# A change to a kernel

A Trainium2 kernel in raw Bass. Each change is traced through the code before it is run; then its result is given, and at the end why.

## The inputs

From the reference program:

~~~python
D_MODEL = 2048
BATCH = 1
SEQ = 256
DEPTH = 2
N_MIXERS = 2
HEAD_DIM = 64
N_HEADS = D_MODEL // HEAD_DIM
SWA_KV_HEADS = 8
SWA_GROUP = N_HEADS // SWA_KV_HEADS
WINDOW = 128
BLOCK = 128
ROPE_THETA = 500000.0
ROT_DIM = HEAD_DIM // 4
D_FF = int(math.ceil((8 * D_MODEL / 3) / 256) * 256)
N_SWA = (DEPTH + 1) // 2
N_FOX = DEPTH // 2
RMS_EPS = 1e-6
kernel_name = "hybrid_swa_sink_fox_swiglu_sandwich"
_drawn_inputs = setup_inputs
def setup_inputs(seed: int = 0) -> dict:
    key = jax.random.key(seed)
    ks = jax.random.split(key, 10)
    f32 = jnp.float32
    x = jax.random.normal(ks[0], (BATCH, SEQ, D_MODEL), f32)
    positions = jnp.broadcast_to(jnp.arange(SEQ, dtype=jnp.int32), (BATCH, SEQ)).astype(jnp.int32)
    norm_gains = 1.0 + 0.05 * jax.random.normal(ks[1], (DEPTH, 4, D_MODEL), f32)
    swa_in_dim = (N_HEADS + 2 * SWA_KV_HEADS) * HEAD_DIM
    swa_w_in = jax.random.normal(ks[2], (N_SWA, D_MODEL, swa_in_dim), f32) * D_MODEL ** -0.5
    swa_sinks = 0.5 * jax.random.normal(ks[3], (N_SWA, N_HEADS), f32)
    swa_w_out = jax.random.normal(ks[4], (N_SWA, N_HEADS * HEAD_DIM, D_MODEL), f32) * (N_HEADS * HEAD_DIM) ** -0.5
    fox_in_dim = 3 * N_HEADS * HEAD_DIM + N_HEADS
    fox_w_in = jax.random.normal(ks[5], (N_FOX, D_MODEL, fox_in_dim), f32) * D_MODEL ** -0.5
    fox_b_f = 2.0 + 0.5 * jax.random.normal(ks[6], (N_FOX, N_HEADS), f32)
    fox_w_out = jax.random.normal(ks[7], (N_FOX, N_HEADS * HEAD_DIM, D_MODEL), f32) * (N_HEADS * HEAD_DIM) ** -0.5
    ffn_w_gate_up = jax.random.normal(ks[8], (DEPTH, D_MODEL, 2 * D_FF), f32) * D_MODEL ** -0.5
    ffn_w_down = jax.random.normal(ks[9], (DEPTH, D_FF, D_MODEL), f32) * D_FF ** -0.5
    return {"x": x, "positions": positions, "norm_gains": norm_gains,
            "swa_w_in": swa_w_in, "swa_sinks": swa_sinks, "swa_w_out": swa_w_out,
            "fox_w_in": fox_w_in, "fox_b_f": fox_b_f, "fox_w_out": fox_w_out,
            "ffn_w_gate_up": ffn_w_gate_up, "ffn_w_down": ffn_w_down}
def setup_inputs(seed=0):
    import zlib
    import numpy as np
    out = dict(_drawn_inputs(seed))
    spreads = {}
    factors = {}
    for name, (base, spread) in spreads.items():
        noise = np.random.default_rng([zlib.crc32(name.encode()), seed]).standard_normal(out[name].shape)
        drawn = base * np.exp(spread * noise) if base else spread * noise
        out[name] = __import__('jax').numpy.asarray(drawn.astype(out[name].dtype))
    for name, factor in factors.items():
        out[name] = (out[name] * factor).astype(out[name].dtype)
    return out
~~~

## The kernel

This version passes the check below. Parts that the changes do not touch are left out, as marked.

~~~python
from contextlib import ExitStack
import concourse.bass as bass
import numpy as np
from concourse import mybir
from concourse.alu_op_type import AluOpType as ALU
F32 = mybir.dt.float32
F32R = mybir.dt.float32r
I32 = mybir.dt.int32
ACT = mybir.ActivationFunctionType
AX = mybir.AxisListType
P = 128
D = 2048
SEQ = 256
NT = SEQ // P
KT = D // P
CH = 512
NC_D = D // CH
DH = 64
NH = D // DH
GH = CH // DH
NG = NH // GH
# ... lines 22 to 25 left out
HALF = ROT // 2
# ... lines 27 to 32 left out
UT = 16
STEPS = NT * UT
RING = 24
STAGE = 8
PAIR = 2
# ... lines 38 to 41 left out
FOX_UNITS = 3 * NG
U_SWA = 0
U_SWA_OUT = U_SWA + SWA_UNITS
U_FFN = [U_SWA_OUT + NC_D, 0]
U_FOX = U_FFN[0] + 3 * FG
U_FOX_OUT = U_FOX + FOX_UNITS
U_FFN[1] = U_FOX_OUT + NC_D
U_END = U_FFN[1] + 3 * FG
STD = dict(scores={6: (0, 1), 22: (2, 3)},
           maxima={6: (0, 1), 8: (2, 3), 22: (4, 5), 24: (6, 7)},
           exps={7: 0, 8: 1, 10: 2, 11: 3, 23: 4, 24: 5, 26: 6, 27: 7},
           scaled={9: 0, 13: 1, 25: 2, 29: 3},
           turned={14: 0, 16: 1, 18: 2, 20: 3, 30: 4, 31: 5, 33: 6, 35: 7},
           pv={22: (0, 1), 38: (2, 3)}, out={23: 0, 39: 1})
LAST = dict(scores={6: (0, 1), 24: (2,), 31: (3,)},
            maxima={6: (0, 1), 8: (2, 3), 24: (4, 5), 31: (6, 7)},
            exps={7: 0, 8: 1, 10: 2, 11: 3, 25: 4, 26: 5, 32: 6, 33: 7},
# ... lines 59 to 64 stand in the diff
X0_REST_STEPS = {1: (24, 26, 28, 30), 2: (27, 29, 31, 32), 3: (24, 26, 28, 30)}
# ... lines 66 to 82 stand in the diff
OUT_TILES = [(c, j) for c, t, j in OUT_STEPS if t == 0 and j < 12] + [(c, j) for c, t, j in OUT_STEPS if t == 0 and j >= 12]
def step_order(s, first=False):
    if first:
        return s // 4 % 2, s // 8 * 4 + s % 4
    return s // UT, s % UT
def transposes_in_order():
    number = {}
    def use(*key):
        number[key] = len(number)
    for u in range(SWA_UNITS + 1):
        if u in (1, 3, 4, 5, 6):
            use("qk", {1: 0}.get(u, u - 1), 1)
# ... lines 95 to 104 stand in the diff
        def sb(name, shape, dt=F32):
            return ctx.enter_context(nc.sbuf_tensor(name, shape, dt))
        def sem(name):
            return ctx.enter_context(nc.semaphore(name))
        ring_hi = sb("ring_hi", [P, RING, CH], F32R)
        ring_lo = sb("ring_lo", [P, RING, CH], F32R)
        stage = sb("stage", [P, STAGE, CH])
# ... lines 112 to 138 left out
        KB = 1024
# ... lines 140 to 142 left out
        def at(name, offset, shape, dt=F32):
            return nc.alloc_sbuf_tensor_at(name, shape, dt, offset=base + offset)
        o_t = at("o_t", 0, [P, KT, SEQ])
        stg = at("stg", 16 * KB, [P, NT, CH])
        v_sb = at("v_sb", 20 * KB, [P, NT, CH])
        k_t = at("k_t", 24 * KB, [P, GH // 2, SEQ])
        q_t = at("q_t", 28 * KB, [P, GH // 2, SEQ])
# ... lines 150 to 155 stand in the diff
        h_lo = at("h_lo", 4 * KB, [P, 4, SEQ], F32R)
        h_sb = at("h_sb", 8 * KB, [P, NT, CH])
        h_t = at("h_t", 12 * KB, [P, 4, SEQ])
        diag = at("diag", 40 * KB, [P, P])
        ssq_end = at("ssq_end", 41 * KB, [P, NC_D + 1])
        fg_raw = at("fg_raw", 0, [P, KT, NH])
        fg_hl = at("fg_hl", 2 * KB, [P, KT, 2, NH], F32R)
# ... lines 163 to 177 left out
        x_loaded = [sem(f"x_loaded{n}") for n in range(NT * NC_D)]
        gains_loaded, pos_loaded, sinks_loaded, bf_loaded, sinks_turned = (
            sem(n) for n in ("gains_loaded", "pos_loaded", "sinks_loaded", "bf_loaded", "sinks_turned"))
        consts_made, gains_tr, gains_made, trig_step, rope_made = (sem(n) for n in ("consts_made", "gains_tr", "gains_made", "trig_step", "rope_made"))
        ident_made, rope_part = sem("ident_made"), sem("rope_part")
        raw_loaded = [sem(f"raw_loaded{k}") for k in range(NSTAGE)]
        hi_ready, lo_ready, tile_used = sem("hi_ready"), sem("lo_ready"), sem("tile_used")
        proj_done, proj_read, roped = sem("proj_done"), sem("proj_read"), sem("roped")
        tr_done, tr_read, qk_turned = sem("tr_done"), sem("tr_read"), sem("qk_turned")
        scored, row_maxed, maxed, exped = sem("scored"), sem("row_maxed"), sem("maxed"), sem("exped")
        pt_done, pt_read, pv_done = sem("pt_done"), sem("pt_read"), sem("pv_done")
        sink_set, den_inverted, normed, o_read = (sem(n) for n in ("sink_set", "den_inverted", "normed", "o_read"))
        ot_hi = [sem(f"ot_hi{t}") for t in range(NT)]
        ot_lo = [sem(f"ot_lo{t}") for t in range(NT)]
        gate_done, gate_read, up_done, hidden = sem("gate_done"), sem("gate_read"), sem("up_done"), sem("hidden")
        ht_done, ht_last, ht_hi, ht_lo = sem("ht_done"), sem("ht_last"), sem("ht_hi"), sem("ht_lo")
        down_done, y_added, y_squared = sem("down_done"), sem("y_added"), sem("y_squared")
        gb_loaded, post_sum, post_mean, post_rstd = sem("gb_loaded"), sem("post_sum"), sem("post_mean"), sem("post_rstd")
        y_gained, x_new = sem("y_gained"), sem("x_new")
        x_sum = sem("x_sum")
        x_squared, pre_mean, pre_rstd = sem("x_squared"), sem("pre_mean"), sem("pre_rstd")
        xt_done, xt_hi, xt_lo = sem("xt_done"), sem("xt_hi"), sem("xt_lo")
        fg_loaded, fg_hi_made, fg_lo_made, fg_done = sem("fg_loaded"), sem("fg_hi_made"), sem("fg_lo_made"), sem("fg_done")
        zt_read, z_done, z_summed = sem("zt_read"), sem("z_done"), sem("z_summed")
# ... lines 202 to 209 stand in the diff
            n_out, kp = out_chunk(u), pr
            if n_out is not None and n_out < 2:
                n_out, j = OUT_TILES[UT * n_out + PAIR * pr]
                kp = j // PAIR
            if u < U_SWA_OUT:
                c = u - U_SWA
                return cols(swa_w_in[0], D + CH * c if c < 2 else CH * (c - 2))
# ... lines 217 to 221 left out
            if u < U_FOX or u >= U_FFN[1]:
                layer = 0 if u < U_FOX else 1
                g, part = divmod(u - U_FFN[layer], 3)
                g = g + i
                if part < 2:
                    return cols(ffn_w_gate_up[layer], g * CH + part * D_FF)
                n, k = divmod(pr, 2)
                return ffn_w_down[layer][bass.ds(g * CH + k * PAIR * P, PAIR * P), n * CH:(n + 1) * CH].rearrange(
# ... lines 230 to 236 stand in the diff
            in_halves = min(max(turn - U_SWA_OUT * UT // STAGE, 0), NC_D * UT // STAGE)
            return 16 * (turn + in_halves)
        def gain_row(u):
            if u < U_SWA_OUT:
                return 0
            if U_FOX <= u < U_FOX_OUT:
# ... lines 243 to 247 left out
        def mixer_unit(u):
            return u - U_SWA if u < U_FFN[0] else SWA_UNITS + NC_D + u - U_FOX
        def wait_stg_turned(eng, u, i, t):
            if u <= U_FOX:
                if u > 0:
                    eng.wait_ge(tr_done, TR[("qk", 5 if u == U_FOX else 0 if u == 2 else u - 1, t)] + 1)
# ... lines 254 to 262 stand in the diff
            return slice(n * CH, (n + 1) * CH)
        def half(h):
            first = (NC_D - 1) * CH + h * CH // 2
            return slice(first, first + CH // 2)
# ... lines 267 to 281 left out
        def ffn_part(u):
            for layer in range(2):
                if U_FFN[layer] <= u < U_FFN[layer] + 3 * FG:
                    return (layer, *divmod(u - U_FFN[layer], 3))
            return None
# ... lines 287 to 303 stand in the diff
            if u == 1:
                return main[2 + t]
            return bank[3 + t] if out_chunk(u) == 1 else main[t]
        def turn_bank(u, t):
            return bank[4] if (u, t) == (0, 1) else pt_ps
        def columns(t, sink=False):
            first = t * (P + 1)
            return slice(first, first + (t + 1) * P + sink)
        def outputs_read(G, half):
            return 2 * (G - G // NG) + half
        def head_outputs(kp, t):
            if kp // 2 == NG - 1:
                return o_ps[:, :].rearrange("p (k m) -> p k m", k=2)[:, :, tok(t)]
# ... lines 317 to 338 stand in the diff
            if U_FOX_OUT <= u < U_FFN[1]:
                return u - U_FOX_OUT
            return None
# ... lines 342 to 347 left out
        def wait_transposed(eng, layer, g, i, t):
            if turned_on_pe(g, t):
                eng.wait_ge(ht_last, layer + 1)
            else:
                eng.wait_ge(ht_done, 2 * (layer * FG + g) - layer + t + 1 + 2 * i)
        def wait_swept(eng, u, i, t, n=0):
            ffn = ffn_part(u)
            if t == 1 and out_chunk(u) == 0:
                eng.wait_ge(tile_used, UT * u + 28)
            elif t == 1:
                eng.wait_ge(tile_used, UT * u + (4 * (n + 1) if ffn and ffn[2] == 2 else UT) + LT * i)
            elif ffn is None:
                eng.wait_ge(proj_done, mixer_unit(u) + 1 + LOOP_UNITS * i)
            elif ffn[2] < 2:
                eng.wait_ge((gate_done, up_done)[ffn[2]], ffn[0] * FG + ffn[1] + 1 + i)
            else:
                eng.wait_ge(down_done, NC_D * (ffn[0] * FG + ffn[1]) + n + 1 + NC_D * i)
# ... lines 365 to 370 left out
        pt_before, qk_before = {}, {}
# ... lines 372 to 381 left out
        def _(sp):
            def load_x(t, q):
                sp.dma_start(x_sb[:, t, col(q)], x[0, tok(t), col(q)]).then_inc(x_loaded[2 * q + t], 16)
            def unit(u, i):
                for pr in range(UT // PAIR):
                    if u == 0 and pr != 1:
                        load_x(pr % 2, pr // 2)
                    pair = u * (UT // PAIR) + pr
                    slot = pair % NSTAGE
                    if pair >= NSTAGE:
                        sp.wait_ge(raw_loaded[slot], 16)
                        sp.wait_ge(lo_ready, PAIR * (pair - NSTAGE + 1) + LT * i)
                    to = stage[:, slot * PAIR:(slot + 1) * PAIR, :]
                    if U_SWA_OUT <= u < U_FFN[0]:
                        for a, rows in enumerate(weights(u, i, pr)):
                            sp.dma_start(to[DH * a:DH * (a + 1)], rows).then_inc(raw_loaded[slot], 16)
# ... lines 398 to 416 left out
        def _(act):
            act.dma_start(gains_in[:, :], norm_gains.rearrange("l g (k p) -> (l g k) p", p=P)).then_inc(gains_loaded, 16)
            def round_tile(u, i, j):
                n = u * UT + j
                pair = n // PAIR
                if j % PAIR == 0:
                    act.wait_ge(raw_loaded[pair % NSTAGE], loads_before(pair) + 16 * LT // STAGE * i)
# ... lines 424 to 443 left out
            def read_projection(u, i, t):
                wait_swept(act, u, i, t)
                n = out_chunk(u)
                if n is not None:
                    ps = out_bank(u, t)
                    nc.scalar.activation(y_sb[:, t, col(n)], ps[:, :], ACT.Identity)
                    nc.scalar.activation(ps[:, :], ps[:, :], ACT.Square,
                                         accum_out=ssq[:, t, n:n + 1]).then_inc(proj_read, 1)
# ... lines 452 to 458 stand in the diff
                    wait_stg_turned(act, u, i, t)
                    dst = stg[:, t, :]
                src = out_bank(u, t)[:, :]
                if 0 < u < U_FOX and not is_v(u):
                    dst = dst.rearrange("p (h a d) -> p a h d", a=2, d=DH)
                    src = src.rearrange("p (a h d) -> p a h d", a=2, d=DH)
                nc.scalar.activation(dst, src, ACT.Identity, scale=pre_r[:, t:t + 1]).then_inc(proj_read, 1)
            def exponentials(G, i, j):
                n = GH * G + j
                act.wait_ge(maxed, n + 1 + GH * i)
                sink = G < NG
                if sink:
                    act.wait_ge(sink_set, HP * G + j // 2 + 1)
                b = j % 4
                for t in range(NT):
                    cols = columns(t, sink)
                    last = nc.scalar.activation(prob[:, b, cols], prob[:, b, cols], ACT.Exp, bias=neg_mx[:, j, t:t + 1],
# ... lines 476 to 482 stand in the diff
                first = 4 * (G % NG) + 2 * g4 + 4 * i
                nc.scalar.activation(o_t[:, bass.ds(first, 2), :], o_ps[:, :].rearrange("p (k m) -> p k m", k=2),
                                     ACT.Identity).then_inc(o_read, 1)
            def o_heads(layer, kp, t):
                G, g4 = divmod(kp, 2)
                if G == NG - 1:
                    act.wait_ge(pv_done, 2 * (NG * layer + G) + g4 + 1)
                else:
                    act.wait_ge(o_read, outputs_read(NG * layer + G, g4) + 1)
                wait_swept(act, (U_SWA_OUT, U_FOX_OUT)[layer] - 1, 0, t)
                nc.scalar.activation(a_hi[:, 2 * kp:2 * kp + 2, tok(t)], head_outputs(kp, t), ACT.Identity).then_inc(ot_hi[t], 1)
            def forget_gate(s):
# ... lines 495 to 499 left out
                if s == FG_STEPS["exp"]:
# ... lines 501 to 503 left out
                    nc.scalar.activation(fz[:, 3], fz[:, 2], ACT.Ln, bias=1.0).then_inc(fz_act, 1)
            def unit(u, i):
                ffn = ffn_part(u)
                for s in range(STEPS):
# ... lines 508 to 510 left out
                        read_projection(0, i, s // 10)
                    if u + 1 in (U_SWA_OUT, U_FOX_OUT) and s in EARLY_O:
                        o_heads(0 if u < U_FOX else 1, EARLY_O[s], 0)
# ... lines 514 to 520 stand in the diff
                            if n == 1 and s == 28:
                                read_projection(u, i, 0)
                        elif u > 0 and s == (30 if u == 1 else 16):
                            read_projection(u, i, 0)
                        if U_FOX <= u <= U_FOX + 1:
                            forget_gate(s + STEPS * (u - U_FOX))
# ... lines 527 to 533 left out
                    if ffn:
                        layer, g, part = ffn
# ... lines 536 to 595 left out
        def _(dve):
            def rest_tile(u, i, j):
# ... lines 598 to 600 left out
                src, hi, lo = stage[:, n % STAGE, :], ring_hi[:, n % RING, :].bitcast(F32), ring_lo[:, n % RING, :]
                if row is None:
                    nc.vector.tensor_tensor(lo, src, hi, ALU.subtract).then_inc(lo_ready, 1)
# ... lines 604 to 606 left out
            def x_rests(b, t, q):
                n, ps = x_part(b, t, q)
                dve.wait_ge(xt_hi, n + 1)
                hi = a_hi[:, 4 * q:4 * q + 4, tok(t)].bitcast(F32)
                nc.vector.tensor_tensor(a_lo[:, 4 * q:4 * q + 4, tok(t)], ps[:, :].rearrange("p (k m) -> p k m", k=4),
                                        hi, ALU.subtract).then_inc(xt_lo, 1)
            def x_mean(b, t):
# ... lines 614 to 619 left out
                nc.vector.tensor_scalar(pre_ms[:, t:t + 1], xsq[:, t:t + 1], 1.0 / D, EPS, ALU.mult, ALU.add).then_inc(pre_mean, 1)
            def y_mean(b, t):
                if b % 2:
                    dve.wait_ge(proj_read, 2 * mixer_unit((U_FFN[0] if b == 1 else U_FFN[1]) - 1) + t + 1)
# ... lines 624 to 628 left out
                nc.vector.tensor_scalar(post_ms[:, t:t + 1], post_ms[:, t:t + 1], 1.0 / D, EPS, ALU.mult, ALU.add).then_inc(post_mean, 1)
            def y_gain(b, t, q):
                dve.wait_ge(gb_loaded, 16 * b)
                if b % 2:
                    dve.wait_ge(proj_read, 2 * mixer_unit((U_FFN[0] if b == 1 else U_FFN[1]) - NC_D + q) + t + 1)
# ... lines 634 to 642 left out
            def read_transposed(u, i, t):
                n = TR[("qk", u, t)]
                dve.wait_ge(tr_done, n + 1 + TR_LOOP * i)
                dst = k_t if u == 0 else q_t
                nc.vector.tensor_copy(dst[:, :, tok(t)], turn_bank(u, t)[:, :].rearrange("p (k m) -> p k m", k=GH // 2)).then_inc(tr_read, 1)
            def turn_keys(u, i, a):
                if a == 0:
                    dve.wait_ge(proj_read, 2 * mixer_unit(u) + 2 + 6 * i)
                for b in range(P // Q):
                    src = stg[Q * a:Q * (a + 1), :, :].rearrange("p t (k b j) -> p t k b j", k=4, j=Q)[:, :, :, b, :]
                    dst = k_t[Q * b:Q * (b + 1), :, :].rearrange("p k (t a i) -> p t k a i", t=NT, i=Q)[:, :, :, a, :]
                    last = nc.vector.transpose(dst, src)
                if a == P // Q - 1:
                    last.then_inc(qk_turned, 1)
            def turn_queries(u, i, half):
                if half == 0:
                    dve.wait_ge(proj_read, 2 * mixer_unit(u) + 1 + 6 * i)
                for a in (2 * half, 2 * half + 1):
                    for b in range(P // Q):
                        src = stg[Q * a:Q * (a + 1), 0, :].rearrange("p (k b j) -> p k b j", k=4, j=Q)[:, :, b, :]
# ... lines 663 to 668 stand in the diff
                dve.wait_ge(scored, n + 1 + GH * i)
                b = j % 4
                if G < NG:
                    if n >= 4:
                        dve.wait_ge(pt_done, n - 3)
                    init = sinks[:, GH * G + 4 * a + m:GH * G + 4 * a + m + 1]
                    add = mask[:, :, :].rearrange("p a b -> p (a b)")
                else:
                    dve.wait_ge(biased, n - GH * NG + 1 + GH * i)
# ... lines 678 to 680 left out
                for t, (lo, hi) in enumerate(((0, P), (P, 3 * P))):
                    dst = prob[:, b, columns(t)]
# ... lines 683 to 685 left out
                last.then_inc(row_maxed, 1)
                dve.wait_ge(row_maxed, n + 1 + GH * i)
                nc.vector.tensor_scalar(neg_mx[:, j, :], row_mx[:, j, :], -1.0, None, ALU.mult).then_inc(maxed, 1)
            def normalise(G, i, m):
                dve.wait_ge(exped, GH * G + 2 * m + 2 + GH * i)
                pair = slice(2 * m, 2 * m + 2)
                nc.vector.reciprocal(rden[:, pair, :], den[:, pair, :]).then_inc(den_inverted, 1)
                dve.wait_ge(den_inverted, HP * G + m + 1 + HP * i)
                for a in range(2):
# ... lines 695 to 698 left out
                    last.then_inc(normed, 1)
            def o_rests(layer, kp, t):
                dve.wait_ge(ot_hi[t], 8 * layer + kp + 1)
                if kp // 2 == NG - 1 and t == 0:
                    dve.wait_ge(ot_hi[1], 8 * layer + kp + 1)
                nc.vector.tensor_tensor(a_lo[:, 2 * kp:2 * kp + 2, tok(t)], head_outputs(kp, t),
                                        a_hi[:, 2 * kp:2 * kp + 2, tok(t)].bitcast(F32), ALU.subtract).then_inc(ot_lo[t], 1)
            def forget_gate(s):
# ... lines 707 to 712 left out
                if s == FG_STEPS["copy"]:
                    dve.wait_ge(fg_done, 1)
                    nc.vector.tensor_copy(z_t[:, :], gate_ps[0][0:2 * NH, 0:SEQ]).then_inc(zt_read, 1)
# ... lines 716 to 733 left out
            def read_cumulated():
                dve.wait_ge(cum_done, 1)
                dve.wait_ge(z_done, 1)
                nc.vector.tensor_scalar(cum_t[:, :], gate_ps[0][0:NH, 0:SEQ], -1.0 / SCALE, None, ALU.mult).then_inc(cum_made, 1)
            def unit(u, i):
                ffn = ffn_part(u)
                for s in range(STEPS):
# ... lines 741 to 758 left out
                    if u - 1 in ENDS:
# ... lines 760 to 767 left out
                        if s in X_REST_STEPS[b]:
                            x_rests(b, 1, X_REST_STEPS[b].index(s))
                        if s in (18, 27):
                            x_mean(b, s // 27)
                    if ffn is None:
                        for v, t in qk_copied(u, s):
                            read_transposed(v, i, t)
# ... lines 775 to 787 stand in the diff
                        if s + STEPS * (u - U_FOX) == FG_STEPS["read"]:
                            read_cumulated()
                    for G, when, at_step in groups(u, s):
                        for j in when["maxima"].get(at_step, ()):
# ... lines 792 to 797 stand in the diff
                        if (part, s) in ((1, 17), (2, 1)):
                            t = 0 if part == 1 else 1
                            dve.wait_ge(gate_read, 2 * f + t + 1 + 2 * i)
                            wait_swept(dve, u if part == 1 else u - 1, i, t)
# ... lines 802 to 827 left out
            def add_y(u, f, i, g, k):
                t, n = divmod(k, NC_D)
                wait_swept(dve, u, i, t, n)
                dst = y_sb[:, t, col(n)]
                if u == U_END - 1 and k == 2 * NC_D - 1:
                    dve.wait_ge(y_added, 8 * (f - 1) + k + 1)
                    for h in range(2):
                        dst = y_sb[:, t, half(h)]
                        nc.vector.tensor_tensor(dst, main[n][:, h * CH // 2:(h + 1) * CH // 2], dst, ALU.add).then_inc(y_added, 1)
                    return
                if g == 0:
                    nc.vector.tensor_copy(dst, main[n][:, :]).then_inc(y_added, 1)
                else:
                    dve.wait_ge(y_added, 8 * (f - 1) + k + 1 + 8 * i)
                    nc.vector.tensor_tensor(dst, main[n][:, :], dst, ALU.add).then_inc(y_added, 1)
# ... lines 843 to 883 left out
            for h in range(2):
                part = slice(h * HALF, (h + 1) * HALF)
# ... lines 886 to 891 left out
            nc.vector.tensor_copy(sinks_p[:, :].rearrange("p (g m a) -> p g m a", g=NG, a=2),
                                  sinks[:, :].rearrange("p (g a m) -> p g m a", g=NG, a=2)).then_inc(sinks_turned, 1)
# ... lines 894 to 907 left out
        def _(pool):
# ... lines 909 to 929 left out
            def rstd(src, dst, t, meaned, count, done):
                pool.wait_ge(meaned, count)
                nc.gpsimd.tensor_tensor(dst[:, t:t + 1], src[:, t:t + 1], half_pow[:, :], ALU.pow).then_inc(done, 1)
            def post(b, t):
                rstd(post_ms, post_r, t, post_mean, 2 * (b - 1) + t + 1, post_rstd)
            def rope(u, t):
                r = max(u - 1, 0)
                pool.wait_ge(proj_read, 2 * u + t + 1)
# ... lines 938 to 951 left out
            def set_sinks(G, m):
                h = GH * G + 2 * m
                if h >= 4:
                    pool.wait_ge(exped, h - 2)
# ... lines 956 to 977 stand in the diff
            for t in range(NT):
                rstd(pre_ms, pre_r, t, pre_mean, t + 1, pre_rstd)
            pool.wait_ge(rope_made, 2)
# ... lines 981 to 990 left out
            for layer in range(2):
                pool.wait_ge(pv_done, 2 * NG * (layer + 1))
                load_gains(2 * layer + 1)
                for b in (2 * layer + 1, 2 * layer + 2):
                    post(b, 0)
                    if b == 2:
                        pool.wait_ge(tile_used, UT * U_FOX)
                        pool.dma_start(fg_raw[:, :, :], fox_w_in[0][:, 3 * D:3 * D + NH].rearrange("(k p) n -> p k n", p=P)).then_inc(fg_loaded, 16)
# ... lines 999 to 1005 left out
                if layer == 0:
                    nc.gpsimd.memset(tri[:, :], 1.0).then_inc(tri_made, 1)
                    pool.wait_ge(tri_made, 1)
                    nc.gpsimd.affine_select(out=tri[:, :], in_=tri[:, :], compare_op=ALU.is_ge, fill=0.0, base=0,
                                            pattern=[[1, P]], channel_multiplier=-1).then_inc(tri_made, 1)
                    pool.wait_ge(cum_made, 1)
# ... lines 1012 to 1023 stand in the diff
                nc.tensor.matmul(dst, hi_a, hi_w, start=start, stop=False)
                nc.tensor.matmul(dst, hi_a, lo_w, start=False, stop=False)
                return nc.tensor.matmul(dst, lo_a, hi_w, start=False, stop=stop)
# ... lines 1027 to 1037 left out
            def free_tr(n, i):
                if n >= 1:
                    pe.wait_ge(tr_read, n + TR_LOOP * i)
            def transpose_qk(u, i, t):
                if u < U_FOX:
                    pe.wait_ge(roped, 2 * max(u - 1, 0) + t + 1)
                else:
                    pe.wait_ge(proj_read, 2 * mixer_unit(u) + t + 1 + 6 * i)
# ... lines 1046 to 1052 stand in the diff
                last.then_inc(tr_done, 1)
            def scores(G, i, m):
                n = GH * G + 2 * m
                if m == 0:
# ... lines 1057 to 1063 stand in the diff
                for lo, hi, keys in ((0, P, P), (P, SEQ, SEQ)):
                    for a in range(2):
                        rows = slice(DH * a, DH * (a + 1))
                        last = nc.tensor.matmul(score_bank(G, 2 * m + a)[:, lo:lo + keys], q_t[rows, m, lo:hi], k_t[rows, b, 0:keys], start=True, stop=True)
                        if lo:
                            last.then_inc(scored, 1)
# ... lines 1070 to 1083 stand in the diff
                elif m % 2 == 0 and n > 0:
# ... lines 1085 to 1099 stand in the diff
                    last = nc.tensor.transpose(xt_ps[t][:, k * P:(k + 1) * P], h_sb[:, t, k * P:(k + 1) * P], ident[:, :])
                last.then_inc(ht_last, 1)
            def forget_gate():
# ... lines 1103 to 1115 left out
            def cumulate():
                pe.wait_ge(fz_dve, 3)
                pe.wait_ge(tri_made, 2)
                dst = gate_ps[0]
                nc.tensor.matmul(dst[0:NH, 0:P], fz[:, 4, 0, :], tri[:, :], start=True, stop=True)
                nc.tensor.matmul(dst[0:NH, P:SEQ], fz[:, 4, 0, :], ones[:, :].to_broadcast([P, P]), start=True, stop=False)
                nc.tensor.matmul(dst[0:NH, P:SEQ], fz[:, 4, 1, :], tri[:, :], start=False, stop=True).then_inc(cum_done, 1)
# ... lines 1123 to 1128 left out
            def accumulator(u, i, t, j):
                ffn = ffn_part(u)
                if ffn is None:
                    m = mixer_unit(u)
                    if j == 0:
                        if u == U_FOX:
# ... lines 1135 to 1141 stand in the diff
                            pe.wait_ge(proj_read, t + 1)
                        elif u > 2:
                            pe.wait_ge(proj_read, 2 * (m - 1) + t + 1 + 6 * i)
                    return out_bank(u, t)
                layer, g, part = ffn
                f = layer * FG + g
                if part < 2:
                    n = 2 * part + t
                    if j == 0:
                        if g > 0:
                            pe.wait_ge(y_added, 8 * (f - 1) + 4 + n + 1 + 8 * i)
                        elif part == 0:
                            pe.wait_ge(proj_read, 2 * mixer_unit(U_FFN[layer] - 1) + t + 1)
# ... lines 1155 to 1164 left out
            def unit(u, i):
                ffn = ffn_part(u)
                down = ffn is not None and ffn[2] == 2
                for s in range(STEPS):
# ... lines 1169 to 1181 left out
                    dst = accumulator(v, i, t, j)
# ... lines 1183 to 1247 left out
~~~

## The check

Each version is built for the chip and then run in the instruction-level simulator with its race detector on. The run must end, and the outputs must be finite and agree with the reference within bounds. A version can fail by a data race, a semaphore race, a deadlock, NaN or inf, wrong values, a read of memory that it has not written, or a refusal by the build. The simulator fills memory that was never written with NaN and refuses most reads of bytes that still belong to an earlier tile. The race detector takes semaphore waits and drains, with what follows from them, as order. Queue order serves between TensorE's matmuls and transposes, except in the row-tile case below; on another engine it does not order a compute instruction's write after an earlier compute instruction's read, whatever the distance. It also counts as data races, when nothing orders them, two engines on one PSUM bank and 32-partition quadrant, reads included; two matmuls from different row tiles of one tiling mode into one bank and quadrant; and two Pool instructions in which different Q7 cores both read or both write the same 16 partitions, the cores being counted from each operand's start partition. A wait on an engine's compute instruction covers its earlier compute instructions. Most reads of SBUF or PSUM bytes last written under another tensor's name are refused, padding included.

## Change 1, to the kernel above

~~~diff
--- before.py
+++ after.py
@@ -59,6 +59,17 @@
             scaled={10: 0, 14: 1, 28: 2, 35: 3},
             turned={15: 0, 17: 1, 19: 2, 21: 3, 31: 4, 33: 5, 38: 6, 40: 7},
             pv={24: (0, 1), 43: (2, 3)}, out={})
+FOX = dict(scores={6: (0, 1), 26: (2, 3)},
+           maxima={6: (0, 1), 12: (2, 3), 26: (4, 5), 32: (6, 7)},
+           exps={7: 0, 8: 1, 13: 2, 14: 3, 27: 4, 28: 5, 33: 6, 34: 7},
+           scaled={11: 0, 17: 1, 31: 2, 37: 3}, turned={},
+           pv={41: (0,), 52: (1,), 61: (2,), 72: (3,)}, out={53: 0, 73: 1})
+FOX_LAST = dict(scores={6: (0, 1), 26: (2, 3)},
+                maxima={6: (0, 1), 8: (2, 3), 26: (4, 5), 28: (6, 7)},
+                exps={7: 0, 8: 1, 10: 2, 11: 3, 27: 4, 28: 5, 30: 6, 31: 7},
+                scaled={9: 0, 13: 1, 29: 2, 33: 3},
+                turned={14: 0, 16: 1, 18: 2, 20: 3, 36: 4, 38: 5, 40: 6, 42: 7},
+                pv={35: (0, 1), 52: (2, 3)}, out={})
 QK_ATTENDED = 22
 HP = GH // 2
 X0_STEPS = {1: (22, 24, 26, 28), 2: (25, 27, 29, 31), 3: (22, 24, 26, 28)}
@@ -66,17 +77,19 @@
 Y_GAIN_STEPS = {2: (23, 28, 30), 4: (23, 27)}
 X_STEPS = {1: (8, 11, 14, 18), 2: (9, 12, 14, 18), 3: (8, 11, 14, 18)}
 X_REST_STEPS = {1: (10, 13, 16, 20), 2: (10, 13, 15, 19), 3: (10, 13, 16, 20)}
-FG_STEPS = dict(split=34, gate=42, copy=44, turn=46, z=48, exp=50, log=52, cumulate=56, read=57)
+FG_STEPS = dict(split=28, gate=36, copy=38, turn=40, z=42, exp=44, log=46, cumulate=50, read=51)
 HIDDEN_TURNED = {(1, 17): (0, 0), (1, 19): (0, 1), (2, 1): (1, 0), (2, 3): (1, 1)}
 HIDDEN_HI = {(1, 25): 0, (2, 5): 1}
 HIDDEN_LO = {(1, 23): 0, (2, 5): 1}
 HIDDEN_LO_LAST = {(1, 23): 0, (2, 9): 1}
 Q = 32
-KEYS_TURNED = {True: (26, 27, 28, 30), False: (3, 7, 11, 15)}
+KEYS_TURNED = (1, 4, 7, 10)
 QUERIES_TURNED = (18, 20)
 EARLY_O = {20 + 2 * kp: kp for kp in range(5)}
 LATE_O = {0: [(0, 1)], 2: [(1, 1)], 4: [(2, 1)], 8: [(3, 1)], 10: [(4, 1)], 12: [(5, 0), (5, 1)],
           26: [(6, 0), (6, 1)], 44: [(7, 0), (7, 1)]}
+LATE_O_FOX = {0: [(0, 1)], 2: [(1, 1)], 4: [(2, 1)], 6: [(3, 1)], 8: [(4, 1)], 10: [(5, 0), (5, 1)],
+              14: [(6, 0), (6, 1)], 27: [(7, 0), (7, 1)]}
 OUT_PHASES = ((0, 0, 0, 10), (0, 1, 0, 10), (0, 0, 10, 12), (0, 1, 10, 12), (1, 0, 0, 12), (1, 1, 0, 12),
               (0, 0, 12, 16), (0, 1, 12, 16), (1, 0, 12, 16), (1, 1, 12, 16))
 OUT_STEPS = [(c, t, j) for c, t, first, end in OUT_PHASES for j in range(first, end)]
@@ -95,10 +108,10 @@
         if u in (0, 2, 3, 4, 5):
             use("qk", u, 0)
     for c in range(NG):
-        use("qk", U_FOX + 3 * c + 2, 1)
+        use("qk", U_FOX + 3 * c + 1, 1)
     return number
 TR = transposes_in_order()
-TR_LOOP = TR[("qk", U_FOX + 8, 1)] - TR[("qk", U_FOX + 5, 1)]
+TR_LOOP = TR[("qk", U_FOX + 7, 1)] - TR[("qk", U_FOX + 4, 1)]
 def build(nc, x, positions, norm_gains, swa_w_in, swa_sinks, swa_w_out,
           fox_w_in, fox_b_f, fox_w_out, ffn_w_gate_up, ffn_w_down, out):
     with ExitStack() as ctx:
@@ -150,6 +163,8 @@
         prob = at("prob", 32 * KB, [P, 4, 3 * P + NT])
         prob_t = at("prob_t", 38 * KB + 256, [P, 4, 3 * P])
         cum_b = at("cum_b", 44 * KB + 256, [P, 4, SEQ])
+        p_f = at("p_f", 38 * KB + 256, [P, 2, P // Q, 6, Q])
+        p_blocks = at("p_blocks", 12 * KB, [P, P // Q, 6 * Q])
         y_sb = at("y_sb", 16 * KB, [P, NT, D])
         g_b = at("g_b", 32 * KB, [P, D])
         h_hi = at("h_hi", 0, [P, 4, SEQ], F32R)
@@ -202,8 +217,11 @@
         fz_dve, fz_act, tri_made, cum_done, cum_made, cum_stored = (sem(n) for n in ("fz_dve", "fz_act", "tri_made", "cum_done", "cum_made", "cum_stored"))
         cum_loaded = [sem(f"cum_loaded{k}") for k in range(4)]
         biased, stored = sem("biased"), sem("stored")
+        p_turned, p_stored, pv_pair = sem("p_turned"), sem("p_stored"), sem("pv_pair")
+        p_loaded = [sem(f"p_loaded{k}") for k in range(2)]
         diag_made, pe_summed, pe_read, pe_stored = sem("diag_made"), sem("pe_summed"), sem("pe_read"), sem("pe_stored")
         cum_dram = nc.dram_tensor("cum_scratch", (NH, SEQ), F32, kind="Internal").ap()
+        p_dram = [nc.dram_tensor(f"p_scratch{m}", (P, 6 * P), F32, kind="Internal").ap() for m in range(HP)]
         def weights(u, i, pr):
             def cols(w, first, row=0):
                 return w[row + pr * PAIR * P:row + (pr + 1) * PAIR * P, bass.ds(first, CH)].rearrange("(k p) n -> p k n", p=P)
@@ -230,7 +248,7 @@
                     "(k p) n -> p k n", p=P)
             if u < U_FOX_OUT:
                 c, part = divmod(u - U_FOX, 3)
-                return cols(fox_w_in[0], c * CH + (D, 2 * D, 0)[part] + i * CH)
+                return cols(fox_w_in[0], c * CH + (D, 0, 2 * D)[part] + i * CH)
             return fox_w_out[0][kp * PAIR * P:(kp + 1) * PAIR * P, bass.ds(CH * n_out, CH)].rearrange("(k p) n -> p k n", p=P)
         def loads_before(pair):
             turn = pair // NSTAGE + 1
@@ -254,9 +272,9 @@
                 return
             c, part = divmod(u - U_FOX, 3)
             if part == 0 and t == 1:
-                eng.wait_ge(tr_done, TR[("qk", u - 1, 1)] + 1 + TR_LOOP * i)
+                eng.wait_ge(tr_done, TR[("qk", u - 2, 1)] + 1 + TR_LOOP * i)
             else:
-                eng.wait_ge(qk_turned, 2 * c + (0 if part == 0 else 1) + 2 * i)
+                eng.wait_ge(qk_turned, 2 * c + part + 2 * i)
         def tok(t):
             return slice(t * P, (t + 1) * P)
         def col(n):
@@ -287,17 +305,18 @@
         def attended(u):
             if 3 <= u <= 6:
                 return u - 3
-            if U_FOX + 3 <= u <= U_FOX_OUT and (u - U_FOX) % 3 == 0:
-                return NG + (u - U_FOX) // 3 - 1
+            if U_FOX <= u < U_FOX_OUT and (u - U_FOX) % 3 == 2:
+                return NG + (u - U_FOX) // 3
             return None
         def groups(u, s):
-            for v, at_step in ((u - 1, s + STEPS), (u, s)):
+            for v, at_step in ((u - 2, s + 2 * STEPS), (u - 1, s + STEPS), (u, s)):
                 G = attended(v)
                 if G is not None:
-                    yield G, LAST if (G + 1) % NG == 0 else STD, at_step
+                    tables = (STD, LAST) if G < NG else (FOX, FOX_LAST)
+                    yield G, tables[(G + 1) % NG == 0], at_step
         def score_bank(G, h):
             m, a = divmod(h, 2)
-            if (G + 1) % NG == 0 and m >= 2:
+            if G == NG - 1 and m >= 2:
                 return bank[(5, 7)[a]]
             return bank[((3, 5), (4, 7))[m % 2][a]]
         def out_bank(u, t):
@@ -317,22 +336,26 @@
             return o_t[:, 2 * kp:2 * kp + 2, tok(t)]
         def head_slot(G, m, a):
             return 2 * m + a
+        def turned_by_dma(G):
+            return NG <= G < 2 * NG - 1
+        def p_number(G, j):
+            return GH * min(G, NG) + j
         def holds_qk(u):
-            return u in (0, 2, 3, 4, 5) or (U_FOX <= u < U_FOX_OUT and (u - U_FOX) % 3 != 1)
+            return u in (0, 2, 3, 4, 5)
         def qk_transposed(u, s):
             if u <= 1:
                 return [(0, t) for t in range(NT) if (u, s) == (1, 14 + 6 * t)]
             found = []
             if u < U_FOX and holds_qk(u) and s == (24 if attended(u) is None else QK_ATTENDED):
                 found.append((u, 0))
-            if holds_qk(u - 1) and s == 4 and not is_v(u):
+            if s == 4 and (holds_qk(u - 1) and not is_v(u) or u >= U_FOX and is_v(u)):
                 found.append((u - 1, 1))
             return found
         def qk_copied(u, s):
             late = attended(u) is not None
             return [(v, t) for v, t in qk_transposed(u, s) if t or not late] + [(v, t) for v, t in qk_transposed(u, s - 1) if not t and late]
         def is_v(u):
-            return u == 1 or (U_FOX <= u < U_FOX_OUT and (u - U_FOX) % 3 == 1)
+            return u == 1 or (U_FOX <= u < U_FOX_OUT and (u - U_FOX) % 3 == 2)
         def out_chunk(u):
             if U_SWA_OUT <= u < U_FFN[0]:
                 return u - U_SWA_OUT
@@ -452,7 +475,7 @@
                     return
                 act.wait_ge(pre_rstd, (0 if u < U_FOX else 4) + t + 1)
                 if is_v(u):
-                    if u > U_FOX + 1:
+                    if u >= U_FOX + 3:
                         act.wait_ge(pv_done, 2 * (NG + (u - U_FOX) // 3) + 2 * i)
                     dst = v_sb[:, t, :]
                 else:
@@ -476,7 +499,7 @@
                                                 accum_out=den[:, j, t:t + 1])
                 last.then_inc(exped, 1)
             def read_probabilities(G, i, j):
-                act.wait_ge(pt_done, GH * G + j + 1 + GH * i)
+                act.wait_ge(pt_done, p_number(G, j) + 1)
                 nc.scalar.activation(prob_t[:, j % 4, :], pt_ps[:, 0:3 * P], ACT.Identity).then_inc(pt_read, 1)
             def read_output(G, i, g4):
                 act.wait_ge(pv_done, 2 * G + g4 + 1 + 2 * i)
@@ -514,7 +537,7 @@
                     if ffn is None:
                         n = out_chunk(u)
                         if n in (0, 1):
-                            for kp, t in LATE_O.get(STEPS * n + s, ()):
+                            for kp, t in (LATE_O if u < U_FOX else LATE_O_FOX).get(STEPS * n + s, ()):
                                 o_heads(0 if u < U_FOX else 1, kp, t)
                             if n == 1 and s in (20, 24):
                                 read_projection(u - 1, i, (s - 20) // 4)
@@ -663,6 +686,16 @@
                         last = nc.vector.transpose(q_t[Q * b:Q * (b + 1), :, Q * a:Q * (a + 1)], src)
                 if half == 1:
                     last.then_inc(qk_turned, 1)
+            def turn_probabilities(G, i, m):
+                n = HP * (G - NG) + m
+                dve.wait_ge(normed, GH * G + 2 * m + 2 + GH * i)
+                if n > 0:
+                    dve.wait_ge(p_stored, 16 * n + 16 * HP * i)
+                pair = prob[:, 2 * m % 4:2 * m % 4 + 2, :]
+                nc.vector.transpose(p_blocks[:, :, 0:2 * Q].rearrange("p b (h i) -> p h b i", i=Q),
+                                    pair[:, :, columns(0)].rearrange("p h (b j) -> p h b j", j=Q))
+                nc.vector.transpose(p_blocks[:, :, 2 * Q:6 * Q].rearrange("p b (h t i) -> p h t b i", t=2, i=Q),
+                                    pair[:, :, columns(1)].rearrange("p h (t b j) -> p h t b j", t=2, j=Q)).then_inc(p_turned, 1)
             def masked_max(G, i, j):
                 n = GH * G + j
                 m, a = divmod(j, 2)
@@ -775,13 +808,13 @@
                         if u + 1 in (U_SWA_OUT, U_FOX_OUT) and s in EARLY_O:
                             o_rests(0 if u < U_FOX else 1, EARLY_O[s], 0)
                         if n in (0, 1):
-                            for kp, t in LATE_O.get(STEPS * n + s, ()):
+                            for kp, t in (LATE_O if u < U_FOX else LATE_O_FOX).get(STEPS * n + s, ()):
                                 o_rests(0 if u < U_FOX else 1, kp, t)
                         if U_FOX <= u < U_FOX_OUT:
-                            c, part = divmod(u - U_FOX, 3)
-                            if part == 1 and s in KEYS_TURNED[c == 0]:
-                                turn_keys(u - 1, i, KEYS_TURNED[c == 0].index(s))
-                            if part == 2 and s in QUERIES_TURNED:
+                            part = (u - U_FOX) % 3
+                            if part == 1 and s in KEYS_TURNED:
+                                turn_keys(u - 1, i, KEYS_TURNED.index(s))
+                            if part == 1 and s in QUERIES_TURNED:
                                 turn_queries(u, i, QUERIES_TURNED.index(s))
                         if U_FOX <= u <= U_FOX + 1:
                             forget_gate(s + STEPS * (u - U_FOX))
@@ -792,6 +825,8 @@
                             masked_max(G, i, j)
                         if at_step in when["scaled"]:
                             normalise(G, i, when["scaled"][at_step])
+                            if turned_by_dma(G):
+                                turn_probabilities(G, i, when["scaled"][at_step])
                     if ffn:
                         layer, g, part = ffn
                         f = layer * FG + g
@@ -956,22 +991,39 @@
                 b = 2 * m % 4
                 nc.gpsimd.tensor_copy(prob[:, b:b + 2, P:3 * P + NT:2 * P + 1],
                                       sinks_p[:, h:h + 2].unsqueeze(2).to_broadcast([P, 2, NT])).then_inc(sink_set, 1)
-            def load_cum(c, i, j):
-                pool.dma_start(cum_b[:, j % 4, :], cum_dram[bass.ds(GH * c + j + GH * i, 1), :].to_broadcast([P, SEQ])).then_inc(
+            def load_cum(c, j):
+                pool.dma_start(cum_b[:, j % 4, :], cum_dram[GH * c + j:GH * c + j + 1, :].to_broadcast([P, SEQ])).then_inc(
                     cum_loaded[j % 4], 16)
-            def bias(c, i, j):
+            def store_probabilities(c, m):
+                pool.wait_ge(p_turned, HP * c + m + 1)
+                pool.dma_start(p_dram[m], p_blocks[:, :, :].rearrange("p b r -> p (b r)")).then_inc(p_stored, 16)
+            def load_probabilities(c, m):
+                pool.wait_ge(p_stored, 16 * (HP * c + m + 1))
+                if m < 2:
+                    pool.wait_ge(pv_done, 2 * (NG + c))
+                elif m == 2:
+                    pool.wait_ge(pv_pair, 2 * c + 1)
+                else:
+                    pool.wait_ge(pv_done, 2 * (NG + c) + 1)
+                blocks = p_dram[m].rearrange("(a j) (b r) -> b j a r", a=P // Q, b=P // Q)
+                for b in range(P // Q):
+                    pool.dma_start(p_f[Q * b:Q * (b + 1), m % 2, :, :, :].rearrange("p a n i -> p a (n i)"), blocks[b]).then_inc(p_loaded[m % 2], 16)
+            def bias(c, j):
                 n = GH * c + j
-                pool.wait_ge(cum_loaded[j % 4], 16 * (GH // 4 * c + j // 4 + 1) + 16 * (GH // 4) * i)
-                pool.wait_ge(pt_done, GH * NG + (n - 3 if j >= 4 else GH * c) + GH * i)
+                pool.wait_ge(cum_loaded[j % 4], 16 * (GH // 4 * c + j // 4 + 1))
+                if n < 4 or c == NG - 1 and j >= 4:
+                    pool.wait_ge(pt_done, GH * NG + max(j - 3, 0))
+                else:
+                    pool.wait_ge(p_turned, (n - 4) // 2 + 1)
                 cb = cum_b[:, j % 4, :]
                 pb = prob[:, j % 4, :]
                 later = pb[:, columns(1)]
                 nc.gpsimd.tensor_tensor(pb[:, columns(0)], cb[:, 0:P], mask[:, 0, :], ALU.add)
                 nc.gpsimd.tensor_copy(later[:, 0:P], cb[:, 0:P])
                 nc.gpsimd.tensor_tensor(later[:, P:SEQ], cb[:, P:SEQ], mask[:, 2, :], ALU.add).then_inc(biased, 1)
-                if j + 4 < GH:
-                    pool.wait_ge(biased, n + 1 + GH * i)
-                    load_cum(c, i, j + 4)
+                if n + 4 < GH * NG:
+                    pool.wait_ge(biased, n + 1)
+                    load_cum((n + 4) // GH, (n + 4) % GH)
             def load_gains(b):
                 layer, which = divmod(b - 1, 2)
                 pool.dma_start(g_b[:, :], norm_gains[layer, 2 * which + 1, :].partition_broadcast(P)).then_inc(gb_loaded, 16)
@@ -1012,12 +1064,26 @@
                     pool.dma_start(cum_dram, cum_t[:, :]).then_inc(cum_stored, 16)
                     pool.wait_ge(cum_stored, 16)
                     pool.wait_ge(y_gained, 16)
-                    with pool.Fori(0, NG) as c:
+                    for j in range(4):
+                        load_cum(0, j)
+                    for c in range(NG):
                         for j in range(4):
-                            load_cum(0, c, j)
-                        for j in range(GH):
-                            bias(0, c, j)
-                        pool.wait_ge(biased, GH * c + GH)
+                            bias(c, j)
+                        if c == NG - 1:
+                            for j in range(4, GH):
+                                bias(c, j)
+                            break
+                        store_probabilities(c, 0)
+                        bias(c, 4)
+                        bias(c, 5)
+                        load_probabilities(c, 0)
+                        store_probabilities(c, 1)
+                        bias(c, 6)
+                        bias(c, 7)
+                        load_probabilities(c, 1)
+                        for m in (2, 3):
+                            store_probabilities(c, m)
+                            load_probabilities(c, m)
         @block.tensor
         def _(pe):
             def product(dst, hi_a, lo_a, hi_w, lo_w, start, stop):
@@ -1046,7 +1112,7 @@
                 if u > 0:
                     free_tr(TR[("qk", u, t)], i)
                 if pt_before[u, t]:
-                    pe.wait_ge(pt_read, pt_before[u, t] + GH * i)
+                    pe.wait_ge(pt_read, pt_before[u, t])
                 src = stg[:, t, :]
                 for k in range(GH // 2):
                     last = nc.tensor.transpose(turn_bank(u, t)[:, k * P:(k + 1) * P], src[:, k * P:(k + 1) * P], ident[:, :])
@@ -1057,7 +1123,7 @@
                     pe.wait_ge(tr_read, TR[("qk", qk_unit(G), 1)] + 1 + TR_LOOP * i)
                     if G >= NG:
                         pe.wait_ge(qk_turned, 2 * (G - NG) + 2 + 2 * i)
-                maxed_before = GH * G + (0, 0, 4, 6 if (G + 1) % NG == 0 else 4)[m]
+                maxed_before = GH * G + (0, 0, 4, 6 if G == NG - 1 else 4)[m]
                 if maxed_before:
                     pe.wait_ge(row_maxed, maxed_before + GH * i)
                 b = G if G < NG else m
@@ -1070,14 +1136,16 @@
             def transpose_p(G, i, j):
                 n = GH * G + j
                 pe.wait_ge(normed, n + 1 + GH * i)
-                if n >= 1:
-                    pe.wait_ge(pt_read, n + GH * i)
-                pe.wait_ge(tr_read, qk_before[G, j] + TR_LOOP * i)
+                if p_number(G, j):
+                    pe.wait_ge(pt_read, p_number(G, j))
+                pe.wait_ge(tr_read, qk_before[G, j])
                 for k in range(3):
                     last = nc.tensor.transpose(pt_ps[:, k * P:(k + 1) * P], prob[:, j % 4, k * P + (k > 0):][:, 0:P], ident[:, :])
                 last.then_inc(pt_done, 1)
             def times_v(G, i, m):
                 n = GH * G + 2 * m
+                if m == 0 and G >= NG:
+                    pe.wait_ge(proj_read, 2 * mixer_unit(qk_unit(G) + 1) + 2 + 6 * i)
                 if m == 2 and (G + 1) % NG == 0:
                     for t in range(NT):
                         pe.wait_ge(ot_lo[t], 8 * (G // NG) + 7)
@@ -1085,15 +1153,25 @@
                     pe.wait_ge(o_read, outputs_read(G, m // 2) + 2 * i)
                 for part, (lo, hi) in enumerate(((0, 2 * P), (2 * P, 3 * P))):
                     for a in range(2):
-                        if part == 0:
-                            pe.wait_ge(pt_read, n + a + 1 + GH * i)
+                        if part == 0 and not turned_by_dma(G):
+                            pe.wait_ge(pt_read, p_number(G, 2 * m + a) + 1)
+                        elif part == 0 and a == 0:
+                            pe.wait_ge(p_loaded[m % 2], 64 * (2 * (G - NG) + m // 2 + 1) + 128 * i)
                         v0 = DH * (2 * G + a) if G < NG else DH * (2 * m + a)
                         dst = o_ps[DH * a:DH * (a + 1), SEQ * (m % 2) + P * part:SEQ * (m % 2 + 1)]
-                        last = nc.tensor.matmul(dst, v_sb[:, part, v0:v0 + DH], prob_t[:, (2 * m + a) % 4, lo:hi], start=part == 0, stop=part == 1)
+                        if not turned_by_dma(G):
+                            p = prob_t[:, (2 * m + a) % 4, lo:hi]
+                        elif part == 0:
+                            p = p_f[:, m % 2, :, a:3 + 2 * a:2 + a, :].rearrange("p a t i -> p t a i")
+                        else:
+                            p = p_f[:, m % 2, :, 3 + 2 * a, :]
+                        last = nc.tensor.matmul(dst, v_sb[:, part, v0:v0 + DH], p, start=part == 0, stop=part == 1)
                 if m % 2:
                     last.then_inc(pv_done, 1)
+                elif turned_by_dma(G):
+                    last.then_inc(pv_pair, 1)
             def qk_unit(G):
-                return 2 + G if G < NG else U_FOX + 3 * (G - NG) + 2
+                return 2 + G if G < NG else U_FOX + 3 * (G - NG) + 1
             def hidden_transposes(f, t):
                 pe.wait_ge(hidden, 2 * f + t + 1)
                 for k in range(4):
@@ -1135,7 +1213,7 @@
                             pe.wait_ge(y_added, 8 * (FG - 1) + 4 + t + 1)
                             pe.wait_ge(y_squared, 4 + t + 1)
                         elif out_chunk(u) == 1:
-                            pe.wait_ge(row_maxed, GH * attended(u - 1) + 4)
+                            pe.wait_ge(row_maxed, GH * (NG - 1) + 4 if u < U_FOX else 2 * GH * NG)
                         elif out_chunk(u) == 2:
                             pe.wait_ge(proj_read, 2 * (m - 2) + t + 1)
                         elif u == 2:
~~~

### Trace

1. Hunks in order.
 - Tables FOX and FOX_LAST; FG_STEPS earlier; KEYS_TURNED becomes a tuple; LATE_O_FOX.
 - TR keys move to `U_FOX + 3 * c + 1`.
 - `p_f` at 38 KB + 256 and `p_blocks` at 12 KB.
 - Semaphores p_turned, p_stored, pv_pair, p_loaded[2]; four DRAM scratches.
 - Fox weights become K, Q, V; wait_stg_turned follows.
 - attended, groups (three units), score_bank, holds_qk, qk_transposed, is_v.
 - V read wait; pt counts through p_number.
 - DVE turn_probabilities; the calls of turn_keys and turn_queries.
 - Pool store/load/bias, with the loop over c unrolled.
 - PE pt waits, times_v reading p_f, and the row_maxed wait of output chunk 1.

2. Space and names. GH=8, NG=4, HP=4. `p_f` is 2·4·6·32·4 = 6144 bytes, 38.25 to 44.25 KB, exactly prob_t's bytes and below cum_b. `p_blocks` is 4·192·4 = 3072 bytes, 12 to 15 KB, inside o_t (16 KB). Does anything read o_t there? read_output writes `first = 4 * (G % NG) + 2 * g4`; groups with G%4 = 3 have `out={}`, and head_outputs takes kp 6 and 7 from o_ps. So o_t rows 12 to 15 are idle, and o_t in use ends at 12 KB. h_t belongs to the FFN phases, separated by the projection chain. The tensors of lines 163 to 177 are not shown.

3. Layout. The first transpose gives, for quadrant a, `p_blocks[32a+j, b, h*32+i]` = prob of query 32a+i, key 32b+j, tile 0. The second fills n = 2+2h+t. The store covers all 768 columns. `"(a j) (b r) -> b j a r"` puts the value at p_f[32b+j, m%2, a, n, i]: the partition is the key, a·32+i the query. times_v part 0 slices `a:3+2*a:2+a`: head 0 gets n=0,2; head 1 gets n=1,4. Part 1 takes n=3 or 5. Rearranged to (t, a, i), the columns are 256 queries in order, and part 1's 128 columns are tile 1 against key tile 1. That matches `(0, 2 * P), (2 * P, 3 * P)` of prob_t. Values agree.

4. Are the operands legal? The second transpose has four nominal free dims; the input's (t b j) is contiguous, and the output's (h t) has one step of 32, so both fold to three or fewer. The Trainium skill describes an instruction's tensor layout as 4-D step/count pairs, with the partition count carried separately. Partitions come from dim 0 and quadrants stay put, which fits the 32×32 block transpose. The moving operand has three free dims, fp32 like prob_t. Whether the builder objects to a 3-D moving shape against a 2-D output is not printed.

5. Pool stores and p_blocks. turn n waits `p_stored, 16 * n`. Pool issues each store after p_turned n+1, and each following load waits `16 * (HP * c + m + 1)` before the next store, so one store is in flight at a time. c=0: turned 1, store, stored 16; turn 1 waits 16. c=2, m=3: turn n=11 waits 176, store 11 raises 192. No shared-count race.

6. p_f reuse and p_loaded. Four loads of 16 make 64. c=0: m=0 fills p_loaded[0] to 64, m=2 to 128. m=2 waits `pv_pair, 2 * c + 1`, raised by times_v(0), which waited for 64. m=3 waits pv_done 2(4+c)+1, raised by times_v(1). The next c waits pv_done 2(4+c), all earlier pairs; for c=0 that is 8, the SWA groups, so prob_t's readers are done. G=7's ACT writes to prob_t wait pt_done 33, on PE after G=6's last p_f read at step 72 (G=7's transposes start at 96+14). Closed.

7. DRAM reuse: could store(c+1, m) overtake load(c, m)? For m=0, turn(c+1,0) needs store(c,3), issued after load(c,2) waited pv_pair, which required load(c,0). For m=1, pv_done in load(c,3) covers it. For m=2,3, load(c+1,0) waited pv_done 2(5+c) first. All ordered.

8. prob slots and bias. n=4 waits p_turned 1, n=8 waits 3 (heads 4,5 of c=0, the same slot 0), n=27 waits 12 of 12. c=3, j=4 waits pt_done 33, the first last-group transpose. cum_loaded: n+4 is loaded only after `biased, n + 1`; counts 16(2c+j//4+1) agree.

9. Does Pool's serial order deadlock? Per group: bias 0-3 feeds DVE 6 and 12; store 0 needs DVE 11; bias 4,5 feeds DVE 26; load 0 needs the prior group's pv, PE step 72 − 96; store 1 needs DVE 17; bias 6,7 feeds DVE 32; store 2 needs DVE 31; load 2 needs PE 41; store 3 needs DVE 37; load 3 needs PE 52. PE 41, 52, 61, 72 need loads 0 to 3 in turn. DVE 37 needs only store 2. The next group's bias 0, needed at 102, follows load 3. No cycle.

10. K, Q, V order. stg: K of c waits queries turned `2 * c` and, for t=1, tr_done of u-2 (the Q unit); Q waits keys `2 * c + 1`. Keys turn in the Q unit at 1 to 10, before ACT's Q read at 16; queries turn at 18, 20; Q's t=1 is transposed at step 4 of the V unit, before scores at 6. k_t's overwrite follows DVE's last scored wait (step 32 of the group) by more than a unit. v_sb: U_FOX+5 waits pv_done 10, G=4 finished; times_v(0) waits both proj_reads of the V unit. Loop offsets 6i, 2i and TR_LOOP = 1 fit one group per trip. The loop's bounds are not shown; forget_gate and the i terms suit a body of U_FOX+3 to +5.

11. The forget gate. The DVE read moves to 51, step 19 of U_FOX+1; the queries' increment is at step 20, and the scores wait for it. So even if gate_ps shares a score bank (its mapping is left out), the read precedes G=4's scores.

12. pt counts: p_number(7,j)=32+j after 32 SWA transposes; transpose_p, read_probabilities and times_v use it. pt_before and qk_before are computed in unprinted lines; no loop group transposes P, so the dropped i terms are right provided those lines count in program order.

13. Tail. G=7 runs in U_FOX+11 and U_FOX_OUT. Score banks 3,5,4,7 are reused; m=3 waits row_maxed 60, and output chunk 1 in banks 3,4 waits 64, all Fox heads. For SWA, 8·3+4 = 28 as before. times_v(2) at step 20 waits ot_lo 15, kp 6, which LATE_O_FOX makes at 14 after pv_done 15 (PE step 3). kp 7 at 27 waits pv_done 16 (step 20); its tiles j≥14 run from step 50. kp 5 at 10 precedes PE 20. o_read: outputs_read(7,0)=12, equal to 6+6. No cycle.

14. Weighing. The riskiest access is p_f overwritten by Pool DMAs while PE may read it; `pool.wait_ge(pv_pair, 2 * c + 1)` and the pv_done waits close it. What remains is unseen: pt_before's lines, hidden aliases, the builder's shape checks. No fault was found, so the forecast is a pass.

Verdict before the run: it passes the check (chance of passing: 77 in 100).

### Result

The version passed the check. It also gave the right result on a Trainium2 chip.

## Why change 1 passed

A near version failed with a data race:

~~~text
RaceCondition: Single-core race (core 0)
READ(v_sb_51) without proper synchronization with prior op WRITE(v_sb_51) which is Activation instruction #1025, but this READ is only synchronized with Activation instructions through #1014.
Prior Instruction I-3125 : ACT Activation wait:S[pre_rstd]>=6 out=[dt.float32@v_sb_51_set+512:[[1024, 128], [1, 512]]] in=[dt.float32@bank1_set:[[512, 128], [1, 512]], 0, dt.float32@pre_r_set+1:[[2, 128], [1, 1]], 0] func=ActivationFunctionType.Identity  update:S[proj_read]++1
[cut]
~~~

From that version to this one:

~~~diff
--- before.py
+++ after.py
@@ -70,5 +70,5 @@
                 scaled={9: 0, 13: 1, 29: 2, 33: 3},
                 turned={14: 0, 16: 1, 18: 2, 20: 3, 36: 4, 38: 5, 40: 6, 42: 7},
-                pv={35: (0, 1), 45: (2, 3)}, out={})
+                pv={35: (0, 1), 52: (2, 3)}, out={})
 QK_ATTENDED = 22
 HP = GH // 2
@@ -89,4 +89,6 @@
 LATE_O = {0: [(0, 1)], 2: [(1, 1)], 4: [(2, 1)], 8: [(3, 1)], 10: [(4, 1)], 12: [(5, 0), (5, 1)],
           26: [(6, 0), (6, 1)], 44: [(7, 0), (7, 1)]}
+LATE_O_FOX = {0: [(0, 1)], 2: [(1, 1)], 4: [(2, 1)], 6: [(3, 1)], 8: [(4, 1)], 10: [(5, 0), (5, 1)],
+              14: [(6, 0), (6, 1)], 27: [(7, 0), (7, 1)]}
 OUT_PHASES = ((0, 0, 0, 10), (0, 1, 0, 10), (0, 0, 10, 12), (0, 1, 10, 12), (1, 0, 0, 12), (1, 1, 0, 12),
               (0, 0, 12, 16), (0, 1, 12, 16), (1, 0, 12, 16), (1, 1, 12, 16))
@@ -536,5 +538,5 @@
                         n = out_chunk(u)
                         if n in (0, 1):
-                            for kp, t in LATE_O.get(STEPS * n + s, ()):
+                            for kp, t in (LATE_O if u < U_FOX else LATE_O_FOX).get(STEPS * n + s, ()):
                                 o_heads(0 if u < U_FOX else 1, kp, t)
                             if n == 1 and s in (20, 24):
@@ -807,5 +809,5 @@
                             o_rests(0 if u < U_FOX else 1, EARLY_O[s], 0)
                         if n in (0, 1):
-                            for kp, t in LATE_O.get(STEPS * n + s, ()):
+                            for kp, t in (LATE_O if u < U_FOX else LATE_O_FOX).get(STEPS * n + s, ()):
                                 o_rests(0 if u < U_FOX else 1, kp, t)
                         if U_FOX <= u < U_FOX_OUT:
@@ -1143,4 +1145,6 @@
             def times_v(G, i, m):
                 n = GH * G + 2 * m
+                if m == 0 and G >= NG:
+                    pe.wait_ge(proj_read, 2 * mixer_unit(qk_unit(G) + 1) + 2 + 6 * i)
                 if m == 2 and (G + 1) % NG == 0:
                     for t in range(NT):
~~~

The weakest point is PE's read of `v_sb`. The change makes V the last of each group's three projections, and `attended` now returns a group for the V unit itself, so the group's attention starts while V is still being projected. ACT's `read_projection` fills `v_sb` by tile and ends in `.then_inc(proj_read, 1)`. For a group turned by DMA, `times_v` at m=0 otherwise waits before part 0 only on `o_read`, which there counts earlier groups' outputs, and on `p_loaded`, which follows the probabilities; neither covers the V unit's ACT read of tile 1.

The line that orders it is `pe.wait_ge(proj_read, 2 * mixer_unit(qk_unit(G) + 1) + 2 + 6 * i)`. `qk_unit(G)` is the Q unit, so adding 1 gives V, and `+ 2` takes both tiles.

The near version lacks that wait. Its message names a read of `v_sb_51` against ACT instruction #1025, known only through #1014. The write is at `+512` of rows of 1024, which is tile 1, and it increments `proj_read`. The reader is likely a `times_v` matmul with `v_sb[:, part, ...]` at part 1; the message does not name it.

Before the change V was part 1 and the Q unit followed, with attention beginning one unit later; Q's own read, later on ACT, stood before the scores. The deciding rule is the check's: semaphore waits make order across engines.

The trace in hindsight. The forecast was right. Step 10 decided it: it states that `times_v` at m=0 waits for both `proj_read` counts of the V unit, which is the wait the near version lacked. Step 14 ranked `p_f` as the riskiest access instead; that reuse is closed as step 6 says, but the near run failed on `v_sb`. Steps 4 and 12 left the builder's shape checks and the lines that fill `pt_before` and `qk_before` open; the build and pass settle these for the simulator, and the chip run gave the right result. Step 10's loop bounds and step 11's `gate_ps` mapping rested on left-out lines.

To carry over. When projections are reordered so that a matmul's operand is now produced last, check that the matmul waits on that operand's own final write, since waits on other operands may previously have implied it.
